# A change to a kernel

A Trainium2 kernel in raw Bass. Each change is traced through the code before it is run; then its result is given, and at the end why.

## The inputs

From the reference program:

~~~python
D_MODEL = 1024
BATCH = 1
SEQ = 1024
DEPTH = 2
DEC_BATCH = 8
DEC_SEQ = 1
PAST_LEN = 4096
PAGE_SIZE = 128
N_AB = (DEPTH + 1) // 2
N_C = DEPTH // 2
SB_HEADS = 8
SB_HEAD_DIM = 64
SB_WIDTH = SB_HEADS * SB_HEAD_DIM
SB_BLOCK = 128
SB_LOGIT_BIAS_INIT = -8.0
GDN_HEADS = 4
GDN_DK = 128
GDN_DV = 128
GDN_WIDTH = GDN_HEADS * GDN_DV
GDN_CONV_DIM = GDN_HEADS * (2 * GDN_DK + GDN_DV)
CONV_W = 4
GDN_CHUNK = 64
AB_SIZES = (SB_WIDTH, SB_WIDTH, SB_WIDTH, SB_WIDTH, GDN_CONV_DIM, GDN_WIDTH, GDN_HEADS, GDN_HEADS)
AB_IN = 4 * SB_WIDTH + GDN_CONV_DIM + GDN_WIDTH + 2 * GDN_HEADS
AB_OUT = SB_WIDTH + GDN_WIDTH
RET_HEADS = 4
RET_DK = D_MODEL // RET_HEADS
RET_DV = 2 * D_MODEL // RET_HEADS
RET_WIDTH = RET_HEADS * RET_DV
RET_CHUNK = 128
ROPE_BASE = 10000.0
C_SIZES = (RET_HEADS * RET_DK, RET_HEADS * RET_DK, RET_WIDTH, RET_WIDTH)
C_IN = 2 * RET_HEADS * RET_DK + 2 * RET_WIDTH
MEM_LEN = 256
XA_HEADS = 4
XA_HEAD_DIM = D_MODEL // XA_HEADS
NORM_EPS = 1e-6
~~~

The reference program's inputs, by name, type and shape:

~~~text
x_prompt: float32 [1, 1024, 1024]
x_sample: float32 [8, 1, 1024]
mem_prompt: float32 [1, 256, 1024]
cache_sb_k: float32 [1, 320, 128, 8, 64]
cache_sb_v: float32 [1, 320, 128, 8, 64]
state_gdn: float32 [1, 8, 4, 128, 128]
state_gdn_conv: float32 [1, 8, 3, 1536]
state_ret: float32 [1, 8, 4, 256, 512]
cache_mem_k: float32 [2, 8, 256, 4, 256]
cache_mem_v: float32 [2, 8, 256, 4, 256]
page_table: int32 [8, 32]
norm_mix_g: float32 [2, 1024]
norm_xa_g: float32 [2, 1024]
w_in_ab: float32 [1, 1024, 4104]
sb_logit_bias: float32 [1, 8]
conv_w_gdn: float32 [1, 4, 1536]
gdn_a_log: float32 [1, 4]
gdn_dt_bias: float32 [1, 4]
gdn_norm_g: float32 [1, 128]
w_out_ab: float32 [1, 1024, 1024]
w_in_c: float32 [1, 1024, 6144]
ret_norm_g: float32 [1, 512]
w_out_c: float32 [1, 2048, 1024]
xa_wq: float32 [2, 1024, 1024]
xa_wk: float32 [2, 1024, 1024]
xa_wv: float32 [2, 1024, 1024]
xa_wo: float32 [2, 1024, 1024]
norm_final_g: float32 [1024]
~~~

## The kernel

This version passes the check below. Parts that the changes do not touch are left out, as marked.

~~~python
import concourse.bass as bass
import numpy as np
from concourse import mybir
from contextlib import ExitStack
from dataclasses import dataclass
D = 1024
T = 1024
S = 8
NT = T + S
MEM = 256
PAST_PAGES = 32
PAGE = 128
N_PHYS = 320
SBH, SBD = 8, 64
GH = 4
# ... lines 16 to 21 left out
NCK = T // CHUNK
EPS = 1e-6
CLIP = 40.0
GDN_SCALE = 128 ** -0.5
AB_Q, AB_K, AB_GATES, AB_V, AB_QKV = 0, 4, 8, 9, 13
# ... lines 27 to 86 left out
    def semaphore(self, name):
        s = self.nc.alloc_semaphore(name)
        self.used = (*self.used, s)
        return s
# ... lines 91 to 114 left out
    def recycle(self, most=100):
        if len(self.used) > most:
            self.nc.all_engine_barrier()
            self.nc.clear_and_free_semaphores(list(self.used))
            self.nc.all_engine_barrier()
            self.used = ()
# ... lines 121 to 145 left out
    nc, ALU, AF, f32, ps = k.nc, k.ALU, k.AF, k.f32, k.ps
    assert n_tiles % 2 == 0
    with ExitStack() as ctx:
        def sem(name):
            return [k.semaphore(k.name(f"{name}{u}")) for u in range(2)]
        raw, loaded, seen = k.raw, k.raw_in, list(k.raw_n)
        stage = ctx.enter_context(nc.sbuf_tensor(k.name("stage"), [128, 2, NT], f32))
        hi_done, lo_done, mm_done, evac_done, stored = (sem(n) for n in ("w_hi_done", "w_lo_done", "mm_done", "evac_done",
                                                                        "stored"))
        def acc(u):
            return ps[:, 3 * u:3 * u + NCH, 0:CH]
        block = ctx.enter_context(nc.Block())
# ... lines 158 to 179 left out
        def _(pool):
            beside(pool, stored)
        @block.vector
        def _(dve):
            def body(i, first, us):
                for u in us:
                    dve.wait_ge(loaded[u], 16 * (i + 1) + 16 * seen[u])
                    if not first:
                        dve.wait_ge(mm_done[u], i)
                    dve.tensor_copy(w_hi[:, u, :], raw[:, u, :]).then_inc(hi_done[u], 1)
                    dve.wait_ge(hi_done[u], i + 1)
                    dve.tensor_tensor(w_lo[:, u, :], raw[:, u, :], w_hi[:, u, :].bitcast(f32),
                                      ALU.subtract).then_inc(lo_done[u], 1)
            seq(dve, n_tiles, body)
        @block.scalar
        def _(act):
            def evacuate(i, u, first, func):
                act.wait_ge(mm_done[u], i + 1)
                if not first:
                    act.wait_ge(stored[u], 16 * i)
                act.activation(stage[:, u, :].rearrange("p (c n) -> p c n", c=NCH), acc(u), func).then_inc(evac_done[u], 1)
            done = 0
            for tiles, func in funcs:
                pairs = (done + tiles) // 2
                if done == 0:
                    for u in range(2):
                        evacuate(0, u, True, func)
                with act.Fori(max(done // 2, 1), pairs) as i:
                    for u in range(2):
                        evacuate(i, u, False, func)
                done += tiles
        @block.tensor
        def _(pe):
            def body(i, first, us):
                for u in us:
                    pe.wait_ge(lo_done[u], i + 1)
                    if not first:
                        pe.wait_ge(evac_done[u], i)
                    for c in range(NCH):
                        for kt in range(KT):
                            o, a, b = ps[:, 3 * u + c, 0:CH], kt * 128, kt * 128 + 128
                            h, l = hi[:, kt, c * CH:c * CH + CH], lo[:, kt, c * CH:c * CH + CH]
                            pe.matmul(o, w_hi[:, u, a:b], h, start=(kt == 0), stop=False)
                            pe.matmul(o, w_hi[:, u, a:b], l, start=False, stop=False)
                            last = pe.matmul(o, w_lo[:, u, a:b], h, start=False, stop=(kt == KT - 1))
                    last.then_inc(mm_done[u], 1)
            seq(pe, n_tiles, body)
# ... lines 227 to 235 left out
def chain(k, passes, hi, lo, final=None, ready=False, next_weights=None, then=None):
    k.recycle()
    nc, ALU, AF, f32, f32r, ps = k.nc, k.ALU, k.AF, k.f32, k.f32r, k.ps
# ... lines 239 to 241 left out
    N = PASS * len(passes)
# ... lines 243 to 250 left out
    with ExitStack() as ctx:
        def sb(name, shape, dt=f32):
            return ctx.enter_context(nc.sbuf_tensor(k.name(name), shape, dt))
        def sem(name):
            return k.semaphore(k.name(name))
        raw, loaded, w_seen = k.raw, k.raw_in, list(k.raw_n)
# ... lines 257 to 262 left out
        stored = [sem(f"stored{u}") for u in range(4)]
# ... lines 264 to 298 left out
        block = ctx.enter_context(nc.Block())
# ... lines 300 to 406 left out
        def _(pool):
            for m in range(1, KT * len(passes)):
                split_low(pool, m).then_inc(lo_done, 1)
# ... lines 410 to 505 left out
def sb_prompt(k, ab, og, cache_k, cache_v, keep):
    k.recycle()
    nc, ALU, AF, f32, f32r, ps = k.nc, k.ALU, k.AF, k.f32, k.f32r, k.ps
# ... lines 509 to 517 left out
    pt, bias_all, qbc, pa, osT, raw, vt = keep.pt, keep.bias_all, keep.qbc, keep.a, keep.osT, keep.kq_raw, keep.vt
# ... lines 519 to 522 left out
        _, c, i = SB_STEPS[t % NS]
        return max(0, 128 * i - 512 * c)
    def top(t):
        _, c, i = SB_STEPS[t % NS]
# ... lines 527 to 532 left out
        p, u, _, _ = step(t)
        return bias_all[:, 2 * p + u:2 * p + u + 1]
    with ExitStack() as ctx:
        def sb(name, shape, dt=f32):
            return ctx.enter_context(nc.sbuf_tensor(k.name(name), shape, dt))
        def sem(name):
            return k.semaphore(k.name(name))
# ... lines 540 to 557 left out
        z_done, zc_done, e_done, l_done, sp_done = (sem(x) for x in ("z", "zc", "e", "l", "sp"))
        acc_done, sum_done, a_done, av_done, og_done, stored, zeroed = (
            sem(x) for x in ("acc", "sum", "a", "av", "og", "stored", "zeroed"))
# ... lines 561 to 565 left out
        block = ctx.enter_context(nc.Block())
# ... lines 567 to 887 left out
        def _(pool):
            pool.memset(zeros[:, :], 0.0).then_inc(zeroed, 1)
            pool.wait_ge(zeroed, 1)
            def later(t):
                n0 = n0_of(t)
                pool.wait_ge(sp_done, t + 1)
                if t >= 2:
                    pool.wait_ge(sum_done, t - 1)
                new, old, x = acc[:, t % 4], acc[:, (t - 2) % 4], sp_[:, t % 3]
                n1 = 512 if top(t) else n0_of(t - 2)
                if n0 < n1:
                    last_op = pool.tensor_tensor(new[:, n0:n0 + 128], x[:, n0:n0 + 128], zeros[:, :], ALU.add)
                if not top(t):
                    pool.wait_ge(acc_done, accs(t - 1))
                    last_op = pool.tensor_tensor(new[:, n1:512], old[:, n1:512], x[:, n1:512], ALU.add)
                last_op.then_inc(acc_done, 1)
            for t in range(NT_):
                if not last_block(t):
                    later(t)
HEAD_MEM, HEAD_Q = 32, 4
HEAD_ORDER = tuple(("mem", n) for n in range(24)) + tuple(("q", n) for n in range(HEAD_Q)) + tuple(
    ("mem", n) for n in range(24, HEAD_MEM))
def head(k, x_t, mem_t, tables, w_ab, w_mem, gains, g_col, hi, lo, ab, mem_kv, keep):
    k.recycle()
    nc, ALU, AF, f32, f32r, ps = k.nc, k.ALU, k.AF, k.f32, k.f32r, k.ps
    N = len(HEAD_ORDER)
    RAW, W, ST = 3, 3, 2
# ... lines 915 to 917 left out
    with ExitStack() as ctx:
        def sb(name, shape, dt=f32):
            return ctx.enter_context(nc.sbuf_tensor(k.name(name), shape, dt))
        def sem(name):
            return k.semaphore(k.name(name))
        x = sb("layer0_in", [128, KT, NT])
        mem, m_hi, m_lo = keep.qbc[:, :, 0:MEM], sb("mem_hi", [128, KT, MEM], f32r), sb("mem_lo", [128, KT, MEM], f32r)
        raw = keep.kq_raw[:, :, :, :].rearrange("p u j n -> p (u j) n")
# ... lines 926 to 929 left out
        x_in = [sem(f"x_in{kt}") for kt in range(KT)]
        loaded = [sem(f"hd_loaded{u}") for u in range(RAW)]
# ... lines 932 to 936 left out
        block = ctx.enter_context(nc.Block())
# ... lines 938 to 1076 left out
TILES_A = 24
# ... lines 1078 to 1084 left out
def sample_buffers(k, ctx):
    nc, f32 = k.nc, k.f32
    def sb(name, shape, dt=f32):
        return ctx.enter_context(nc.sbuf_tensor(k.name(name), shape, dt))
# ... lines 1089 to 1100 left out
def weave(k, w_ab, hi, lo, ab, cache_k, cache_v, page_table, bias, keep):
    k.recycle(0)
    nc, ALU, AF, f32, f32r, ps = k.nc, k.ALU, k.AF, k.f32, k.f32r, k.ps
# ... lines 1104 to 1107 left out
    NE = AB_V - AB_K
    N = NE + TILES_A
    SUMB, CB, OB = 6, 6, 7
    pt, bias_all, qbc, a, osT = keep.pt, keep.bias_all, keep.qbc, keep.a, keep.osT
    with ExitStack() as ctx:
        def sb(name, shape, dt=f32):
            return ctx.enter_context(nc.sbuf_tensor(k.name(name), shape, dt))
        def sem(name):
            return k.semaphore(k.name(name))
        raw = sb("wv_raw", [128, 3, KT * 128])
# ... lines 1118 to 1125 left out
        loaded = [sem(f"w_loaded{n}") for n in range(3)]
        hi_done, lo_done, mm_done, evac_done = sem("w_hi"), sem("w_lo"), sem("mm"), sem("evac")
        stored = [sem(f"w_stored{n}") for n in range(2)]
# ... lines 1129 to 1133 left out
        block = ctx.enter_context(nc.Block())
# ... lines 1135 to 1155 left out
        def _(pool):
            pool.wait_ge(pt_in, 16)
            for s in range(NW):
                for j in range(NJ):
                    if NJ * s + j >= 2:
                        pool.wait_ge(pv_done, NJ * s + j - 1)
                    pages(pool, cache_v, vp, v_in, s, j)
# ... lines 1163 to 1204 left out
        def _(dve):
# ... lines 1206 to 1231 left out
            def sums(s):
# ... lines 1233 to 1279 left out
        def _(act):
            def q_copy(s):
                act.wait_ge(q_rows, s + 1)
                act.copy(qbc[:, s, :], ps[:, 6 + s % 2, :]).then_inc(q_copied, 1)
            def softplus(s):
                act.wait_ge(zc_done, s + 1)
                act.activation(zc[:, :], zc[:, :], AF.Exp).then_inc(e_done, 1)
                act.wait_ge(e_done, s + 1)
                act.activation(zc[:, :], zc[:, :], AF.Ln, bias=k.c("ones")[:, 0:1]).then_inc(l_done, 1)
            def weights(s):
# ... lines 1290 to 1292 left out
                act.activation(a[:, :], zc[:, :], AF.Exp).then_inc(a_done, 1)
            def column(s):
                act.wait_ge(col_done, s + 1)
                act.copy(osT[:, :, s:s + 1], ps[:, CB, W:W + 4].rearrange("p (f o) -> p f o", o=1)).then_inc(os_done, 1)
            def evacuate(n):
                act.wait_ge(mm_done, n + 1)
                if n >= 2:
                    act.wait_ge(stored[n % 2], 16 * (n // 2))
# ... lines 1301 to 1303 left out
                act.dma_start(ab[tile_of(n)], stage[:, n % 2, :]).then_inc(stored[n % 2], 16)
# ... lines 1305 to 1323 left out
            for u in range(2):
                act.wait_ge(stored[u], 16 * len(range(u, N, 2)))
        @block.tensor
        def _(pe):
            def rows(s):
                if s >= 2:
                    pe.wait_ge(q_copied, s - 1)
                for f in range(4):
                    last = pe.matmul(ps[:, 6 + s % 2, f * 128:f * 128 + 128],
                                     qs[:, f, s:s + 1].broadcast_to((128, 128)), k.c("ident"), start=True, stop=True)
                last.then_inc(q_rows, 1)
            def sums(s):
                pe.wait_ge(sp_done, s + 1)
# ... lines 1337 to 1378 left out
            for n in range(NE):
                for c in range(NCH):
                    chunk(n, c)
                if n < 3:
                    rows(2 + 2 * n)
                    rows(3 + 2 * n)
            pe.wait_ge(q_copied, S)
            sums(0)
            for s in range(NW):
                for j in range(NJ):
                    for unit in units_at(NJ * s + j):
                        chunk(NE + unit // NCH, unit % NCH)
                    if j == 0 and s >= 1:
                        columns(s - 1)
                    if j == NJ - 1:
# ... lines 1394 to 1404 stand in the diff
            return ctx.enter_context(nc.sbuf_tensor(k.name(name), shape, f32))
        def sem(name):
            return k.semaphore(k.name(name))
        x = sb("conv_x", [128, N, TAPS - 1 + NT])
        new, buf = sb("conv_new", [128, N, S]), sb("conv_buf", [128, N, S, TAPS - 1])
        w = sb("conv_w", [128, N, TAPS])
        diag = sb("taps", [128, GH, TAPS, 128])
        acc = sb("conv_acc", [128, 2, T])
# ... lines 1413 to 1428 stand in the diff
        def conv_banks(i):
# ... lines 1430 to 1440 stand in the diff
            sp.wait_ge(tail_done, 1)
            sp.dma_start(conv_s.rearrange("t p s j -> p t s j"), tail[:, :, :, :]).then_inc(tail_stored, 16)
            sp.wait_ge(silu_v_done, GH)
            sp.wait_ge(silu_s_done, 1)
# ... lines 1445 to 1457 stand in the diff
                for j in range(TAPS):
                    last = pool.tensor_tensor(diag[:, i, j, :], k.c("ident"),
                                              w[:, NQK + i, j:j + 1].broadcast_to((128, 128)), ALU.mult)
# ... lines 1461 to 1466 stand in the diff
                pe.wait_ge(x_in[t // GROUP], 16)
                pe.wait_ge(diag_done, i + 1)
                if i >= 2:
                    pe.wait_ge(silu_v_done, i - 1)
                for b in range(HALVES):
                    for j in range(TAPS):
# ... lines 1473 to 1480 stand in the diff
                    pe.wait_ge(log_done, t - 1)
                for c in range(NCH):
                    last = pe.matmul(sums(t)[:, c], k.c("ones"), x[:, t, c * CH:c * CH + CH], start=True, stop=True)
# ... lines 1484 to 1489 stand in the diff
                dve.wait_ge(small_in, 32)
                for j in range(TAPS):
                    src = buf[:, :, :, j] if j < TAPS - 1 else new[:, :, :]
                    ws = w[:, :, j:j + 1].broadcast_to((128, N, S))
                    if j == 0:
                        dve.tensor_tensor(acc_s[:, :, :], src, ws, ALU.mult).then_inc(chain_s, 1)
# ... lines 1496 to 1499 left out
                    dve.tensor_tensor(acc_s[:, :, :], acc_s[:, :, :], term[:, :, :], ALU.add).then_inc(chain_s, 1)
                dve.tensor_copy(tail[:, :, :, 0:TAPS - 2], buf[:, :, :, 1:TAPS - 1])
                dve.tensor_copy(tail[:, :, :, TAPS - 2], new[:, :, :]).then_inc(tail_done, 1)
            for t in range(NQK):
                dve.wait_ge(x_in[t // GROUP], 16)
                if t >= 2:
                    dve.wait_ge(silu_done, t - 1)
                a = acc[:, t % 2, :]
                dve.tensor_scalar(a, x[:, t, 0:T], w[:, t, 0:1], None, ALU.mult).then_inc(chain, 1)
                for j in range(1, TAPS):
# ... lines 1510 to 1528 stand in the diff
                if t == 1:
                    act.wait_ge(chain_s, 2 * TAPS - 1)
                    act.activation(y[:, :, T:NT], acc_s[:, :, :], AF.Silu).then_inc(silu_s_done, 1)
                    act.wait_ge(silu_s_done, 1)
                    square(0)
                if t:
                    square(t)
                if t % 2:
                    i = t // 2
# ... lines 1538 to 1543 stand in the diff
                act.wait_ge(ss_done, t + 1)
                if t >= 2:
                    act.wait_ge(y_done, t - 1)
# ... lines 1547 to 1553 stand in the diff
        def sb(name, shape):
            return ctx.enter_context(nc.sbuf_tensor(k.name(name), shape, f32))
        beta = sb("beta", [128, NCK + 1, GH])
# ... lines 1557 to 1680 stand in the diff
    assert NCK == 2 * GH
    NP = 2 * GH
    NI = NCK // 2
    LEVELS = 7
    with ExitStack() as ctx:
        def sb(name, shape):
            return ctx.enter_context(nc.sbuf_tensor(k.name(name), shape, f32))
        def sem(name):
            return k.semaphore(k.name(name))
# ... lines 1690 to 1695 left out
        loaded, v_in, clip_done, exp_done, dec_done = (sem(n) for n in ("loaded", "v_in", "clip", "exp", "dec"))
# ... lines 1697 to 1699 left out
        kt_done, vt_done, kbe_done, kd_done, vb_done, w_done, u_done, wc_done, uc_done, er_done, qe_done = (
# ... lines 1701 to 1703 left out
        se = sb("state_decayed", [128, GH, 128])
# ... lines 1705 to 1708 left out
        st = sb("sample_states", [128, GH, S, 128])
        qkv = sb("sample_qkv", [128, 3 * GH, S])
        kbs, vbs = sb("sample_k_scaled", [128, GH, S]), sb("sample_v_scaled", [128, GH, S])
        s_done, ws_done, vn_done, ds_done, se_done, o_done, p_stored = (
            sem(n) for n in ("s", "ws", "vn", "ds", "se", "o", "p_st"))
        sq_done, ss_done, log_done, r_done, y_done, out_done = (sem(n) for n in ("sq", "ss", "log", "r", "y", "out"))
        qkv_in, scaled_done, decayed, rows_done, st_done, so_done, st_stored = (
            sem(n) for n in ("qkv_in", "scaled", "decayed", "rows", "st", "so", "st_st"))
        st_in = [sem(f"st_in{h}") for h in range(GH)]
        out_stored, gate_in = ([sem(f"{n}{u}") for u in range(2)] for n in ("out_st", "gate_in"))
        ROWS_BANK = (6, 6, 0, 2)
# ... lines 1720 to 1726 left out
        def sums(c):
# ... lines 1728 to 1760 left out
        block = ctx.enter_context(nc.Block())
        @block.sync
        def _(sp):
# ... lines 1764 to 1769 left out
            def load_states(h):
                sp.dma_start(st[:, h], state_in[:, h].rearrange("s p n -> p s n")).then_inc(st_in[h], 16)
# ... lines 1772 to 1777 left out
            def store_states(h):
                sp.wait_ge(st_done, 2 * h + 2)
                sp.dma_start(state_s[:, h].rearrange("s p n -> p s n"), st[:, h]).then_inc(st_stored, 16)
# ... lines 1781 to 1783 left out
            sp.dma_start(qkv[:, :, :], conv[:, :, T:NT].rearrange("t p n -> p t n")).then_inc(qkv_in, 16)
# ... lines 1785 to 1825 left out
        def _(dve):
# ... lines 1827 to 1833 left out
                dve.tensor_tensor(dec[:, :, :], dec[:, :, :], mask(k.c("tri")), ALU.mult).then_inc(dec_done, 1)
# ... lines 1835 to 1842 left out
            def new_states(h):
                dve.wait_ge(rows_done, h + 1)
                dve.wait_ge(decayed, h + 1)
                for n in range(S):
                    rows = ps[:, ROWS_BANK[h] + n // 4, n % 4 * 128:n % 4 * 128 + 128]
# ... lines 1848 to 1904 left out
                            dve.tensor_tensor(t_[:, j, :], half_mask(k.c("ident")), m1[:, j, :],
                                              ALU.subtract).then_inc(t_done, 1)
# ... lines 1907 to 1916 left out
                            dve.tensor_tensor(tt[:, j, :], half_mask(k.c("ident")), half_bank(2, half),
                                              ALU.subtract).then_inc(tt_done, 1)
# ... lines 1919 to 2214 left out
def cross_attend(k, xq, kv, kv0, mem_k, mem_v, s0, og, layer):
    k.recycle()
    nc, ALU, AF, f32, ps = k.nc, k.ALU, k.AF, k.f32, k.ps
# ... lines 2218 to 2229 left out
    with ExitStack() as ctx:
        def sb(name, shape):
            return ctx.enter_context(nc.sbuf_tensor(k.name(name), shape, f32))
        def sem(name):
            return k.semaphore(k.name(name))
# ... lines 2235 to 2240 left out
        head_in, stored = ([sem(f"{n}{u}") for u in range(2)] for n in ("head_in", "stored"))
        (vt_done, v_done, s_done, mx_done, nmx_done, e_done, rs_done, p_done, t_done, pt_done, o_done, oc_done) = (
            sem(n) for n in ("vt", "v", "s", "mx", "nmx", "e", "rs", "p", "t", "pt", "o", "oc"))
# ... lines 2244 to 2260 left out
        block = ctx.enter_context(nc.Block())
# ... lines 2262 to 2344 left out
            def rows(s):
                if s == 0:
                    pe.wait_ge(q_in, 16)
                else:
                    pe.wait_ge(dot_done, s)
                for f in range(KT):
                    last = pe.matmul(ps[:, 6 + f // 4, f % 4 * 128:f % 4 * 128 + 128],
                                     qs[:, f, s:s + 1].broadcast_to((128, 128)), k.c("ident"), start=True, stop=True)
                last.then_inc(rows_done, 1)
# ... lines 2354 to 2515 left out
def first_rotation(k, pool, stored, cc, rope, tiles):
    cs, x, t, qk = tiles
    table, x_in, parts, rotated = (k.semaphore(k.name(n)) for n in ("table", "rot_in", "rot_products", "rotated"))
# ... lines 2519 to 2530 left out
def retention(k, cc, og, gains, ret_const, state_in, state_p, state_s, tiles):
    k.recycle(40)
    nc, ALU, AF, f32, ps = k.nc, k.ALU, k.AF, k.f32, k.ps
    G = RH * NCK
    DV = 4
    NV, NG, NSL = 3, 3, 2
# ... lines 2537 to 2549 left out
    with ExitStack() as ctx:
        def sb(name, shape, dt=f32):
            return ctx.enter_context(nc.sbuf_tensor(k.name(name), shape, dt))
        def sem(name):
            return k.semaphore(k.name(name))
# ... lines 2555 to 2569 left out
        sel = sb("rs_sel", [128, 2, S, 128], k.f32r)
# ... lines 2571 to 2582 left out
            sem(n) for n in ("rows", "scaled", "new", "so", "so_rows", "so_all", "so_copied"))
        zeroed, vr_done, vr_hi_done, vr_lo_done, sel_done, ks_done, qz_done = (
            sem(n) for n in ("zeroed", "vr", "vr_hi", "vr_lo", "sel", "ks", "qz"))
        x_in, parts, rotated = sem("rot_in"), sem("rot_products"), sem("rotated")
# ... lines 2587 to 2597 left out
        block = ctx.enter_context(nc.Block())
        @block.sync
        def _(sp):
# ... lines 2601 to 2606 left out
            def gates(g):
                h, c, cols = at(g)
                if g >= NG:
                    sp.wait_ge(gr_done, index["o", g - NG] + 1)
                sp.dma_start(gate[:, g % NG], cc[C_Z + 4 * h:C_Z + 4 * h + 4, :, cols].rearrange("t p n -> p t n")
                             ).then_inc(gate_in[g % NG], 16)
# ... lines 2613 to 2662 left out
        def _(pe):
# ... lines 2664 to 2670 left out
            def rows(g):
                h, c, cols = at(g)
                if g == 0:
                    pe.wait_ge(vr_hi_done, RH)
                    pe.wait_ge(vr_lo_done, RH)
                if c == 0:
                    pe.wait_ge(sel_done, h + 1)
                if g >= 1:
                    pe.wait_ge(new_done, 2 * g)
                pe.matmul(ps[:, 7, :], sel[:, h % 2, c, :], v_hi[:, :], start=True, stop=False)
                pe.matmul(ps[:, 7, :], sel[:, h % 2, c, :], v_lo[:, :], start=False, stop=True).then_inc(rows_done, 1)
# ... lines 2682 to 2894 left out
        def _(act):
# ... lines 2896 to 2943 left out
            for h in range(RH):
                a = 32 * h
                act.copy(v_hi[a:a + S, :], ps[a:a + S, 7, :]).then_inc(vr_hi_done, 1)
# ... lines 2947 to 2966 left out
        def _(pool):
            def scaled_gate(item):
                i, w = index[item], width(item)
                pool.wait_ge(r_done, i + 1)
                if item[0] == "o":
                    pool.wait_ge(gate_in[item[1] % NG], 16 * (item[1] // NG + 1))
# ... lines 2973 to 2979 left out
            def load(h, j):
# ... lines 2981 to 2984 left out
                pool.dma_start(x[:, :, :], cc[t0:t0 + 2].rearrange("t p n -> p t n")).then_inc(x_in, 16)
            load(1, 0)
            for g in range(G):
# ... lines 2988 to 2990 left out
                if h < RH:
                    for i in ROTATE_AT[g % NCK]:
# ... lines 2993 to 2997 left out
                        pool.wait_ge(x_in, 16 * (2 * h - 1 + i // 4))
# ... lines 2999 to 3015 left out
G_MIX, G_XA, G_FINAL, G_GDN, G_RET, G_W = 0, 16, 32, 40, 41, 45
def trunk_program(nc, ins, outs, upto=99):
# ... lines 3018 to 3022 left out
    def name(x):
        count[0] += 1
        return f"{x}_{count[0]}"
    k.name = name
    with ExitStack() as ctx:
        def scratch(n, shape):
            return nc.dram_tensor(n, shape, f32, kind="Internal").ap()
        ab = scratch("ab", (AB_TILES, 128, NT))
        cc = scratch("cc", (C_TILES, 128, NT))
        og = scratch("og", (16, 128, NT))
        xq = scratch("xq", (KT, 128, NT))
        conv = scratch("conv", (12, 128, NT))
        k.ps = ctx.enter_context(nc.psum_tensor("ps", [128, 8, 512], f32))
        consts = ctx.enter_context(nc.sbuf_tensor("consts_sb", [128, CONST_W], f32))
        sb_mask = ctx.enter_context(nc.sbuf_tensor("sb_mask_sb", [128, 128], f32))
        gains = ctx.enter_context(nc.sbuf_tensor("gains_sb", [128, G_W], f32))
# ... lines 3039 to 3045 left out
        with ExitStack() as stack:
            keep = sample_buffers(k, stack)
            a, b = halves(NT)
            with a as hi, b as lo:
                head(k, ins["x_t"], ins["mem_t"], ((gains[:, :], ins["gains"]), (consts[:, :], ins["consts"]),
                                                   (sb_mask[:, :], ins["sb_mask"])),
                     ins["w_ab"], ins["w_mem"], gains, G_MIX, hi, lo, ab, outs["mem_kv_t"], keep)
                weave(k, ins["w_ab"], hi, lo, ab, ins["cache_k"], ins["cache_v"], ins["page_table"], ins["sb_bias"], keep)
            sb_prompt(k, ab, og, ins["cache_k"], ins["cache_v"], keep)
        x = ctx.enter_context(nc.sbuf_tensor("residual", [128, KT, NT], f32))
        k.x, k.sumsq = x, ctx.enter_context(nc.sbuf_tensor("sumsq", [128, NT], f32))
        k.raw, k.raw_n = ctx.enter_context(nc.sbuf_tensor("w_raw", [128, 2, KT * 128], f32)), [0, 0]
        k.raw_in, k.cached_early = ([nc.alloc_semaphore(f"{n}{u}") for u in range(2)] for n in ("raw_in", "cached_early"))
        k.y_in, k.y_n = [nc.alloc_semaphore(f"in_raw{kt}") for kt in range(KT)], [0] * KT
# ... lines 3060 to 3067 stand in the diff
        if upto < 5:
            return
        k.y = ctx.enter_context(nc.sbuf_tensor("in_raw", [128, KT, CH], f32))
        with nc.sbuf_tensor("w_halves", [128, 2 * KT * KT * 128], k.f32r) as k.w_halves:
            pass
        k.w_words = ctx.enter_context(nc.sbuf_tensor("w_words", [128, 2 * KT * KT * 128], f32))
# ... lines 3074 to 3077 left out
        def queries(layer):
            return Pass(ins["w_xq"], KT * layer, norm=(gains, G_XA + KT * layer), out=xq)
        def attention_next(layer):
            return {"next_weights": (ins["w_xo"], KT * layer),
# ... lines 3082 to 3092 left out
        with a as hi, b as lo:
            chain(k, (attended(0), Pass(ins["w_c"], 0, norm=(gains, G_MIX + KT), out=cc)), hi, lo, ready=True,
                  next_weights=(ins["w_c"], KT))
# ... lines 3096 to 3119 left out
def kernel(**inputs):
# ... lines 3121 to 3124 left out
    ins = {n: nc.dram_tensor(f"in_{n}", arrays[n].shape, mybir.dt.from_np(arrays[n].dtype), kind="ExternalInput").ap()
           for n in INPUTS}
    outs = {n: nc.dram_tensor(f"out_{n}", shape, mybir.dt.float32, kind="ExternalOutput").ap()
# ... lines 3128 to 3132 left out
def layout(inputs):
# ... lines 3134 to 3137 left out
    gates = np.concatenate([ga, gb, np.zeros((D, 120), w.dtype)], axis=1)
# ... lines 3139 to 3153 left out
    cols = [i["norm_mix_g"].reshape(16, 128), i["norm_xa_g"].reshape(16, 128), i["norm_final_g"].reshape(8, 128),
            i["gdn_norm_g"].reshape(1, 128), i["ret_norm_g"].reshape(4, 128)]
# ... lines 3156 to 3169 left out
def unpack(got):
# ... lines 3171 to 3174 left out
    conv_s = got["conv_s"].reshape(1536, S, 3).transpose(1, 2, 0)[None]
# ... lines 3176 to 3183 left out
~~~

## The check

Each version is built for the chip and then run in the instruction-level simulator with its race detector on. The run must end, and the outputs must be finite and agree with the reference within bounds. A version can fail by a data race, a semaphore race, a deadlock, NaN or inf, wrong values, a read of memory that it has not written, or a refusal by the build. The simulator fills memory that was never written with NaN and refuses most reads of bytes that still belong to an earlier tile.

## Change 1, to the kernel above

~~~diff
--- before.py
+++ after.py
@@ -1394,11 +1394,10 @@
                         sums(s + 1)
                     values(s, j)
             columns(NW - 1)
-def gdn_front(k, ab, conv, conv_w, conv_buf, conv_s):
+def gdn_front(k, ab, conv, conv_w, conv_buf, conv_s, a_log, dt_bias, beta, cols, gs, gc_rows):
     k.recycle()
     nc, ALU, AF, f32, ps = k.nc, k.ALU, k.AF, k.f32, k.ps
     N, NQK, TAPS, GROUP = 3 * GH, 2 * GH, 4, 2
-    OUTS = 4
     HALVES = T // 512
     with ExitStack() as ctx:
         def sb(name, shape):
@@ -1413,16 +1412,35 @@
         term, acc_s = sb("conv_term", [128, N, S]), sb("conv_acc_s", [128, N, S])
         y = sb("silu", [128, N, NT])
         tail = sb("conv_tail", [128, N, S, TAPS - 1])
-        r, out = sb("l2_r", [128, 2, NT]), sb("l2_out", [128, OUTS, NT])
+        r = sb("l2_r", [128, 2, NT])
         x_in = [sem(f"x_in{g}") for g in range(N // GROUP)]
         w_in, small_in, zeroed, diag_done, chain, conv_done, pe_conv_done, chain_s, tail_done = (
             sem(n) for n in ("w_in", "small_in", "zeroed", "diag", "chain", "conv", "pe_conv", "chain_s", "tail"))
         silu_done, silu_v_done, silu_s_done, sq_done, ss_done, log_done, r_done, y_done, v_stored, tail_stored = (
             sem(n) for n in ("silu", "silu_v", "silu_s", "sq", "ss", "log", "r", "y", "v_st", "tail_st"))
-        stored = [sem(f"st{u}") for u in range(OUTS)]
+        stored = sem("st")
+        NG, NTT = NCK * GH, NCK + 1
+        raw = sb("gates_raw", [8, NT])
+        al, db = sb("a_log_rows", [128, GH]), sb("dt_rows", [128, GH])
+        gt = sb("gates", [128, NTT, 8])
+        gx, e, u, ln_u, rest, ru, g = (sb(n, [128, NTT, GH]) for n in ("sx", "se", "su", "sl", "sd", "sr", "sg"))
+        eg_s = sb("eg_s", [S, GH])
+        last_less = sb("last_less", [128, NG])
+        sel = sb("sel", [S, 2, GH, S])
+        (gates_in, rows_in, gt_zeroed, transposed, gt_done, gx_done, clip_done, e_done, u_done, ru_done, rest_done, rest2_done,
+         ln_done, log1p_done, sp_done, al_done, g_done, sums_done, row_done, row_copied, c0_done, c1_done, c2_done,
+         c3_done, c1b_done, beta_done, eg_done, sel_done, sel_sum, gs_done) = (
+            sem(n) for n in ("gates_in", "rows_in", "gt_zeroed", "transposed", "gt", "x", "clip", "e", "u", "ru", "rest", "rest2",
+                             "ln", "log1p", "sp", "al", "g", "sums", "row", "row_copied", "c0", "c1", "c2", "c3",
+                             "c1b", "beta", "eg", "sel", "sel_sum", "gs"))
+        rows = lambda v: v[:, None, :].broadcast_to((128, NTT, GH))
+        flat = lambda v: v[:, 0:NCK, :].rearrange("p t h -> p (t h)")
+        turned, g_sums, g_totals = ps[:, 7, 0:8 * NTT], ps[:, 7, 128:128 + NG], ps[:, 7, 192:192 + NG]
+        selected = ps[:, 7, 256:256 + 2 * GH * S]
+        ROWS_AT = ((0, 1, 2), (3, 4, 5), (6, 7), ())
         block = ctx.enter_context(nc.Block())
-        order = [g for pair in zip(range(NQK // GROUP), range(NQK // GROUP, N // GROUP)) for g in pair]
-        order += [g for g in range(N // GROUP) if g not in order]
+        order = [m for pair in zip(range(NQK // GROUP), range(NQK // GROUP, N // GROUP)) for m in pair]
+        order += [m for m in range(N // GROUP) if m not in order]
         def sums(t):
             b = 4 if t % 2 == 0 else 0
             return ps[:, b:b + NCH, 0:CH]
@@ -1430,11 +1448,14 @@
             return ps[:, 2 * (i % 2):2 * (i % 2) + HALVES, :]
         @block.sync
         def _(sp):
+            sp.dma_start(raw[:, :], ab[AB_GATES][0:8, :]).then_inc(gates_in, 16)
+            sp.dma_start(al[:, :], a_log.broadcast_to((128, GH))).then_inc(rows_in, 16)
+            sp.dma_start(db[:, :], dt_bias.broadcast_to((128, GH))).then_inc(rows_in, 16)
             sp.dma_start(w[:, :, :], conv_w).then_inc(w_in, 16)
-            for n, g in enumerate(order):
-                a = AB_QKV + GROUP * g
-                sp.dma_start(x[:, GROUP * g:GROUP * g + GROUP, TAPS - 1:TAPS - 1 + T],
-                             ab[a:a + GROUP, :, 0:T].rearrange("t p n -> p t n")).then_inc(x_in[g], 16)
+            for n, m in enumerate(order):
+                a = AB_QKV + GROUP * m
+                sp.dma_start(x[:, GROUP * m:GROUP * m + GROUP, TAPS - 1:TAPS - 1 + T],
+                             ab[a:a + GROUP, :, 0:T].rearrange("t p n -> p t n")).then_inc(x_in[m], 16)
                 if n == 2:
                     sp.dma_start(new[:, :, :], ab[AB_QKV:AB_QKV + N, :, T:NT].rearrange("t p n -> p t n")).then_inc(small_in, 16)
                     sp.dma_start(buf[:, :, :, :], conv_buf.rearrange("t p s j -> p t s j")).then_inc(small_in, 16)
@@ -1445,13 +1466,13 @@
             sp.dma_start(conv[NQK:N].rearrange("t p n -> p t n"), y[:, NQK:N, :]).then_inc(v_stored, 16)
             for t in range(NQK):
                 sp.wait_ge(y_done, t + 1)
-                sp.dma_start(conv[t], out[:, t % OUTS, :]).then_inc(stored[t % OUTS], 16)
-            for u in range(OUTS):
-                sp.wait_ge(stored[u], 16 * (NQK // OUTS))
+                sp.dma_start(conv[t], y[:, t, :]).then_inc(stored, 16)
+            sp.wait_ge(stored, 16 * NQK)
             sp.wait_ge(v_stored, 16)
             sp.wait_ge(tail_stored, 16)
         @block.gpsimd
         def _(pool):
+            pool.memset(gt[:, NCK, :], 0.0).then_inc(gt_zeroed, 1)
             pool.memset(x[:, :, 0:TAPS - 1], 0.0).then_inc(zeroed, 1)
             pool.wait_ge(w_in, 16)
             for i in range(GH):
@@ -1461,6 +1482,23 @@
                 last.then_inc(diag_done, 1)
         @block.tensor
         def _(pe):
+            def chunk_rows(n):
+                if n >= 3:
+                    pe.wait_ge(row_copied, n - 2)
+                for j in range(4):
+                    a = 4 * n + j
+                    last = pe.matmul(ps[:, 4 + n % 3, 128 * j:128 * j + 128],
+                                     g[:, a // GH, a % GH:a % GH + 1].broadcast_to((128, 128)), k.c("tri"),
+                                     start=True, stop=True)
+                last.then_inc(row_done, 1)
+            pe.wait_ge(gates_in, 16)
+            for t in range(NTT):
+                n = min(128, NT - 128 * t)
+                last = pe.transpose(turned[0:n, 8 * t:8 * t + 8], raw[:, 128 * t:128 * t + n], k.c("ident")[0:8, 0:8])
+            last.then_inc(transposed, 1)
+            pe.wait_ge(g_done, 1)
+            pe.matmul(g_sums, k.c("tri"), flat(g), start=True, stop=True)
+            pe.matmul(g_totals, k.c("ones"), flat(g), start=True, stop=True).then_inc(sums_done, 1)
             pe.wait_ge(zeroed, 1)
             for i in range(GH):
                 t = NQK + i
@@ -1473,8 +1511,15 @@
                         last = pe.matmul(ps[:, 2 * (i % 2) + b, :], diag[:, i, j, :], x[:, t, 512 * b + j:512 * b + j + 512],
                                          start=(j == 0), stop=(j == TAPS - 1))
                 last.then_inc(pe_conv_done, 1)
+                for n in ROWS_AT[i]:
+                    chunk_rows(n)
+            pe.wait_ge(sel_done, 2)
+            pe.matmul(selected, k.c("ones")[0:S, :], sel[:, :, :, :].rearrange("s a h t -> s (a h t)"),
+                      start=True, stop=True).then_inc(sel_sum, 1)
             for t in range(NQK):
                 pe.wait_ge(sq_done, t + 1)
+                if t == 0:
+                    pe.wait_ge(row_copied, NG // 4)
                 if t == 1:
                     pe.wait_ge(silu_v_done, GH)
                 if t >= 2:
@@ -1484,6 +1529,47 @@
                 last.then_inc(ss_done, 1)
         @block.vector
         def _(dve):
+            def gates():
+                dve.wait_ge(transposed, 1)
+                dve.wait_ge(gt_zeroed, 1)
+                dve.tensor_copy(gt[:, 0:NCK, :], turned[:, 0:8 * NCK].rearrange("p (t h) -> p t h", h=8)).then_inc(gt_done, 1)
+                dve.tensor_copy(gt[0:S, NCK, :], turned[0:S, 8 * NCK:8 * NCK + 8]).then_inc(gt_done, 1)
+                dve.wait_ge(gt_done, 2)
+                dve.wait_ge(rows_in, 32)
+                dve.tensor_tensor(gx[:, :, :], gt[:, :, 0:GH], rows(db), ALU.add).then_inc(gx_done, 1)
+                dve.wait_ge(gx_done, 1)
+                dve.tensor_scalar(e[:, :, :], gx[:, :, :], CLIP, None, ALU.min).then_inc(clip_done, 1)
+                dve.wait_ge(e_done, 1)
+                dve.tensor_scalar(u[:, :, :], e[:, :, :], 1.0, None, ALU.add).then_inc(u_done, 1)
+                dve.wait_ge(u_done, 1)
+                dve.scalar_tensor_tensor(rest[:, :, :], u[:, :, :], -1.0, e[:, :, :], ALU.add, ALU.subtract).then_inc(rest_done, 1)
+                dve.reciprocal(ru[:, :, :], u[:, :, :]).then_inc(ru_done, 1)
+                dve.wait_ge(rest_done, 1)
+                dve.wait_ge(ru_done, 1)
+                dve.tensor_tensor(rest[:, :, :], rest[:, :, :], ru[:, :, :], ALU.mult).then_inc(rest2_done, 1)
+                dve.wait_ge(rest2_done, 1)
+                dve.wait_ge(ln_done, 1)
+                dve.tensor_tensor(ln_u[:, :, :], ln_u[:, :, :], rest[:, :, :], ALU.subtract).then_inc(log1p_done, 1)
+                dve.wait_ge(log1p_done, 1)
+                dve.tensor_tensor(gx[:, :, :], gx[:, :, :], ln_u[:, :, :], ALU.max).then_inc(sp_done, 1)
+                dve.wait_ge(sp_done, 1)
+                dve.wait_ge(al_done, 1)
+                dve.scalar_tensor_tensor(g[:, :, :], gx[:, :, :], -1.0, rows(al), ALU.mult, ALU.mult).then_inc(g_done, 1)
+            def chunk_sums():
+                dve.wait_ge(sums_done, 1)
+                dve.tensor_copy(cols[:, 0, :], g_sums).then_inc(c0_done, 1)
+                dve.wait_ge(c0_done, 1)
+                dve.tensor_tensor(last_less[:, :], g_totals, cols[:, 0, :], ALU.subtract).then_inc(c2_done, 1)
+            def sample_gates():
+                dve.wait_ge(eg_done, 1)
+                dve.wait_ge(beta_done, 1)
+                eye = k.c("ident")[0:S, None, 0:S].broadcast_to((S, GH, S))
+                dve.tensor_tensor(sel[:, 0], eye, eg_s[:, :, None].broadcast_to((S, GH, S)), ALU.mult).then_inc(sel_done, 1)
+                dve.tensor_tensor(sel[:, 1], eye, beta[0:S, NCK, :, None].broadcast_to((S, GH, S)),
+                                  ALU.mult).then_inc(sel_done, 1)
+                dve.wait_ge(c1_done, 1)
+                dve.tensor_tensor(cols[:, 1, :], cols[:, 1, :], flat(beta), ALU.mult).then_inc(c1b_done, 1)
+            gates()
             dve.wait_ge(zeroed, 1)
             dve.wait_ge(w_in, 16)
             def samples():
@@ -1510,19 +1596,39 @@
                     dve.wait_ge(chain, (TAPS - 1) * t + j)
                     dve.scalar_tensor_tensor(a, x[:, t, j:j + T], w[:, t, j:j + 1], a, ALU.mult,
                                              ALU.add).then_inc(chain if j < TAPS - 1 else conv_done, 1)
+                if t == 0:
+                    chunk_sums()
                 if t == 1:
                     samples()
+                if t == 2:
+                    sample_gates()
+            dve.wait_ge(sel_sum, 1)
+            dve.tensor_copy(gs[:, :, :], selected.rearrange("p (a n) -> p a n", a=2)).then_inc(gs_done, 1)
             for t in range(NQK):
                 dve.wait_ge(r_done, t + 1)
-                if t >= OUTS:
-                    dve.wait_ge(stored[t % OUTS], 16 * (t // OUTS))
-                dve.scalar_tensor_tensor(out[:, t % OUTS, :], y[:, t, :], GDN_SCALE if t < GH else 1.0, r[:, t % 2, :],
+                dve.scalar_tensor_tensor(y[:, t, :], y[:, t, :], GDN_SCALE if t < GH else 1.0, r[:, t % 2, :],
                                          ALU.mult, ALU.mult).then_inc(y_done, 1)
         @block.scalar
         def _(act):
             def square(t):
                 act.wait_ge(silu_done, t + 1)
                 act.activation(x[:, t, 0:NT], y[:, t, :], AF.Square).then_inc(sq_done, 1)
+            act.preload_act_table_set("natural_log_exp_and_others")
+            act.wait_ge(rows_in, 32)
+            act.activation(al[:, :], al[:, :], AF.Exp).then_inc(al_done, 1)
+            act.wait_ge(clip_done, 1)
+            act.activation(e[:, :, :], e[:, :, :], AF.Exp).then_inc(e_done, 1)
+            act.wait_ge(u_done, 1)
+            act.activation(ln_u[:, :, :], u[:, :, :], AF.Ln).then_inc(ln_done, 1)
+            act.wait_ge(g_done, 1)
+            act.activation(eg_s[:, :], g[0:S, NCK, :], AF.Exp).then_inc(eg_done, 1)
+            act.wait_ge(c0_done, 1)
+            act.activation(cols[:, 1, :], cols[:, 0, :], AF.Exp).then_inc(c1_done, 1)
+            act.wait_ge(c2_done, 1)
+            act.activation(cols[:, 3, :], g_totals, AF.Exp).then_inc(c3_done, 1)
+            act.activation(cols[:, 2, :], last_less[:, :], AF.Exp).then_inc(c3_done, 1)
+            act.wait_ge(gt_done, 2)
+            act.activation(beta[:, :, :], gt[:, :, GH:8], AF.Sigmoid).then_inc(beta_done, 1)
             for t in range(NQK):
                 act.wait_ge(conv_done, t + 1)
                 act.activation(y[:, t, 0:T], acc[:, t % 2, :], AF.Silu).then_inc(silu_done, 1)
@@ -1538,6 +1644,10 @@
                     act.wait_ge(pe_conv_done, i + 1)
                     act.activation(y[:, NQK + i, 0:T].rearrange("p (b n) -> p b n", b=HALVES), conv_banks(i),
                                    AF.Silu).then_inc(silu_v_done, 1)
+                    for n in ROWS_AT[i]:
+                        act.wait_ge(row_done, n + 1)
+                        act.copy(gc_rows[:, 4 * n:4 * n + 4, :].rearrange("p a n -> p (a n)"),
+                                 ps[:, 4 + n % 3, :]).then_inc(row_copied, 1)
             act.preload_act_table_set("natural_log_exp_and_others")
             for t in range(NQK):
                 rr = r[:, t % 2, :]
@@ -1547,7 +1657,7 @@
                 act.activation(rr.rearrange("p (c n) -> p c n", c=NCH), sums(t), AF.Ln, bias=k.c("eps")).then_inc(log_done, 1)
                 act.wait_ge(log_done, t + 1)
                 act.activation(rr, rr, AF.Exp, scale=-0.5).then_inc(r_done, 1)
-def gdn(k, ab, conv, og, gains, a_log, dt_bias, state_in, state_p, state_s, copies, next_weights):
+def gdn(k, ab, conv, conv_ends, og, gains, a_log, dt_bias, state_in, state_p, state_s, copies, next_weights):
     nc, ALU, AF, f32, ps = k.nc, k.ALU, k.AF, k.f32, k.ps
     NG = NCK * GH
     with ExitStack() as ctx:
@@ -1557,124 +1667,8 @@
         cols = sb("cols", [128, 4, NG])
         gs = sb("gs", [128, 2, GH * S])
         with nc.sbuf_tensor(k.name("gc_rows"), [128, NG, 128], f32) as gc_rows:
-            gdn_gates(k, ab, a_log, dt_bias, beta, cols, gs, gc_rows)
+            gdn_front(k, ab, conv, *conv_ends, a_log, dt_bias, beta, cols, gs, gc_rows)
             gdn_delta(k, conv, og, gains, ab, beta, cols, gs, gc_rows, state_in, state_p, state_s, copies, next_weights)
-def gdn_gates(k, ab, a_log, dt_bias, beta, cols, gs, gc_rows):
-    k.recycle()
-    nc, ALU, AF, f32, ps = k.nc, k.ALU, k.AF, k.f32, k.ps
-    NG, NTT = NCK * GH, NCK + 1
-    with ExitStack() as ctx:
-        def sb(name, shape):
-            return ctx.enter_context(nc.sbuf_tensor(k.name(name), shape, f32))
-        def sem(name):
-            return k.semaphore(k.name(name))
-        raw = sb("gates_raw", [8, NT])
-        al, db = sb("a_log_rows", [128, GH]), sb("dt_rows", [128, GH])
-        gt = sb("gates", [128, NTT, 8])
-        x, e, u, ln_u, rest, ru, g = (sb(n, [128, NTT, GH]) for n in ("sx", "se", "su", "sl", "sd", "sr", "sg"))
-        eg_s = sb("eg_s", [S, GH])
-        last_less = sb("last_less", [128, NG])
-        sel = sb("sel", [S, 2, GH, S])
-        (gates_in, loaded, zeroed, transposed, gt_done, x_done, clip_done, e_done, u_done, ru_done, rest_done, rest2_done,
-         ln_done, log1p_done, sp_done, al_done, g_done, sums_done, row_done, row_copied, c0_done, c1_done, c2_done,
-         c3_done, c1b_done, beta_done, eg_done, sel_done, sel_sum, gs_done) = (
-            sem(n) for n in ("gates_in", "loaded", "zeroed", "transposed", "gt", "x", "clip", "e", "u", "ru", "rest", "rest2",
-                             "ln", "log1p", "sp", "al", "g", "sums", "row", "row_copied", "c0", "c1", "c2", "c3",
-                             "c1b", "beta", "eg", "sel", "sel_sum", "gs"))
-        block = ctx.enter_context(nc.Block())
-        rows = lambda v: v[:, None, :].broadcast_to((128, NTT, GH))
-        flat = lambda v: v[:, 0:NCK, :].rearrange("p t h -> p (t h)")
-        @block.sync
-        def _(sp):
-            sp.dma_start(raw[:, :], ab[AB_GATES][0:8, :]).then_inc(gates_in, 16)
-            sp.dma_start(al[:, :], a_log.broadcast_to((128, GH))).then_inc(loaded, 16)
-            sp.dma_start(db[:, :], dt_bias.broadcast_to((128, GH))).then_inc(loaded, 16)
-        @block.gpsimd
-        def _(pool):
-            pool.memset(gt[:, NCK, :], 0.0).then_inc(zeroed, 1)
-        @block.tensor
-        def _(pe):
-            pe.wait_ge(gates_in, 16)
-            for t in range(NTT):
-                n = min(128, NT - 128 * t)
-                last = pe.transpose(ps[0:n, 0, 8 * t:8 * t + 8], raw[:, 128 * t:128 * t + n], k.c("ident")[0:8, 0:8])
-            last.then_inc(transposed, 1)
-            pe.wait_ge(g_done, 1)
-            pe.matmul(ps[:, 1, 0:NG], k.c("tri"), flat(g), start=True, stop=True)
-            pe.matmul(ps[:, 2, 0:NG], k.c("ones"), flat(g), start=True, stop=True).then_inc(sums_done, 1)
-            for n in range(NG):
-                if n >= 16 and n % 4 == 0:
-                    pe.wait_ge(row_copied, n // 4 - 3)
-                last = pe.matmul(ps[:, 4 + n // 4 % 4, n % 4 * 128:n % 4 * 128 + 128],
-                                 g[:, n // GH, n % GH:n % GH + 1].broadcast_to((128, 128)), k.c("tri"),
-                                 start=True, stop=True)
-                if n % 4 == 3:
-                    last.then_inc(row_done, 1)
-            pe.wait_ge(sel_done, 2)
-            pe.matmul(ps[:, 3, 0:2 * GH * S], k.c("ones")[0:S, :], sel[:, :, :, :].rearrange("s a h t -> s (a h t)"),
-                      start=True, stop=True).then_inc(sel_sum, 1)
-        @block.vector
-        def _(dve):
-            dve.wait_ge(transposed, 1)
-            dve.wait_ge(zeroed, 1)
-            dve.tensor_copy(gt[:, 0:NCK, :], ps[:, 0, 0:8 * NCK].rearrange("p (t h) -> p t h", h=8)).then_inc(gt_done, 1)
-            dve.tensor_copy(gt[0:S, NCK, :], ps[0:S, 0, 8 * NCK:8 * NCK + 8]).then_inc(gt_done, 1)
-            dve.wait_ge(gt_done, 2)
-            dve.wait_ge(loaded, 32)
-            dve.tensor_tensor(x[:, :, :], gt[:, :, 0:GH], rows(db), ALU.add).then_inc(x_done, 1)
-            dve.wait_ge(x_done, 1)
-            dve.tensor_scalar(e[:, :, :], x[:, :, :], CLIP, None, ALU.min).then_inc(clip_done, 1)
-            dve.wait_ge(e_done, 1)
-            dve.tensor_scalar(u[:, :, :], e[:, :, :], 1.0, None, ALU.add).then_inc(u_done, 1)
-            dve.wait_ge(u_done, 1)
-            dve.scalar_tensor_tensor(rest[:, :, :], u[:, :, :], -1.0, e[:, :, :], ALU.add, ALU.subtract).then_inc(rest_done, 1)
-            dve.reciprocal(ru[:, :, :], u[:, :, :]).then_inc(ru_done, 1)
-            dve.wait_ge(rest_done, 1)
-            dve.wait_ge(ru_done, 1)
-            dve.tensor_tensor(rest[:, :, :], rest[:, :, :], ru[:, :, :], ALU.mult).then_inc(rest2_done, 1)
-            dve.wait_ge(rest2_done, 1)
-            dve.wait_ge(ln_done, 1)
-            dve.tensor_tensor(ln_u[:, :, :], ln_u[:, :, :], rest[:, :, :], ALU.subtract).then_inc(log1p_done, 1)
-            dve.wait_ge(log1p_done, 1)
-            dve.tensor_tensor(x[:, :, :], x[:, :, :], ln_u[:, :, :], ALU.max).then_inc(sp_done, 1)
-            dve.wait_ge(sp_done, 1)
-            dve.wait_ge(al_done, 1)
-            dve.scalar_tensor_tensor(g[:, :, :], x[:, :, :], -1.0, rows(al), ALU.mult, ALU.mult).then_inc(g_done, 1)
-            dve.wait_ge(sums_done, 1)
-            dve.tensor_copy(cols[:, 0, :], ps[:, 1, 0:NG]).then_inc(c0_done, 1)
-            dve.wait_ge(c0_done, 1)
-            dve.tensor_tensor(last_less[:, :], ps[:, 2, 0:NG], cols[:, 0, :], ALU.subtract).then_inc(c2_done, 1)
-            dve.wait_ge(eg_done, 1)
-            dve.wait_ge(beta_done, 1)
-            eye = k.c("ident")[0:S, None, 0:S].broadcast_to((S, GH, S))
-            dve.tensor_tensor(sel[:, 0], eye, eg_s[:, :, None].broadcast_to((S, GH, S)), ALU.mult).then_inc(sel_done, 1)
-            dve.tensor_tensor(sel[:, 1], eye, beta[0:S, NCK, :, None].broadcast_to((S, GH, S)),
-                              ALU.mult).then_inc(sel_done, 1)
-            dve.wait_ge(c1_done, 1)
-            dve.tensor_tensor(cols[:, 1, :], cols[:, 1, :], flat(beta), ALU.mult).then_inc(c1b_done, 1)
-            dve.wait_ge(sel_sum, 1)
-            dve.tensor_copy(gs[:, :, :], ps[:, 3, 0:2 * GH * S].rearrange("p (a n) -> p a n", a=2)).then_inc(gs_done, 1)
-        @block.scalar
-        def _(act):
-            act.wait_ge(loaded, 32)
-            act.activation(al[:, :], al[:, :], AF.Exp).then_inc(al_done, 1)
-            act.wait_ge(clip_done, 1)
-            act.activation(e[:, :, :], e[:, :, :], AF.Exp).then_inc(e_done, 1)
-            act.wait_ge(u_done, 1)
-            act.activation(ln_u[:, :, :], u[:, :, :], AF.Ln).then_inc(ln_done, 1)
-            act.wait_ge(gt_done, 2)
-            act.activation(beta[:, :, :], gt[:, :, GH:8], AF.Sigmoid).then_inc(beta_done, 1)
-            act.wait_ge(g_done, 1)
-            act.activation(eg_s[:, :], g[0:S, NCK, :], AF.Exp).then_inc(eg_done, 1)
-            act.wait_ge(c0_done, 1)
-            act.activation(cols[:, 1, :], cols[:, 0, :], AF.Exp).then_inc(c1_done, 1)
-            act.wait_ge(c2_done, 1)
-            act.activation(cols[:, 2, :], last_less[:, :], AF.Exp).then_inc(c3_done, 1)
-            act.activation(cols[:, 3, :], ps[:, 2, 0:NG], AF.Exp).then_inc(c3_done, 1)
-            for n in range(NG // 4):
-                act.wait_ge(row_done, n + 1)
-                act.copy(gc_rows[:, 4 * n:4 * n + 4, :].rearrange("p a n -> p (a n)"),
-                         ps[:, 4 + n % 4, :]).then_inc(row_copied, 1)
 def gdn_delta(k, conv, og, gains, ab, beta, cols, gs, gc_rows, state_in, state_p, state_s, copies, next_weights):
     k.recycle()
     nc, ALU, AF, f32, ps = k.nc, k.ALU, k.AF, k.f32, k.ps
@@ -3060,8 +3054,7 @@
         k.head0_in = nc.alloc_semaphore("head0_in")
         if upto < 4:
             return
-        gdn_front(k, ab, conv, ins["conv_w"], ins["gdn_conv"], outs["conv_s"])
-        gdn(k, ab, conv, og, gains, ins["a_log"], ins["dt_bias"], ins["gdn_state"], outs["gdn_p"], outs["gdn_s"], [
+        gdn(k, ab, conv, (ins["conv_w"], ins["gdn_conv"], outs["conv_s"]), og, gains, ins["a_log"], ins["dt_bias"], ins["gdn_state"], outs["gdn_p"], outs["gdn_s"], [
             (x[:, :, :], ins["x_t"].rearrange("t p n -> p t n")),
             (outs["sb_k_t"], ab[AB_K:AB_K + 4]), (outs["sb_v_t"], ab[AB_V:AB_V + 4]),
             (outs["conv_p"], ab[AB_QKV:AB_QKV + 12, :, T - 3:T])], (ins["w_oab"], 0))
~~~

### Trace

1. Hunks in order.
 - `gdn_front` signature: takes `a_log, dt_bias, beta, cols, gs, gc_rows`; `OUTS` goes.
 - Tiles: `out` (4 x NT) goes, `stored` becomes one semaphore; the gate tiles (`raw`, `al`, `db`, `gt`, `gx`...`g`, `sel`), 30 semaphores and bank 7 views `turned`, `g_sums`, `g_totals`, `selected` arrive; the loop variable `g` becomes `m`.
 - SP: three gate loads; stores read `y[:, t, :]`.
 - Pool: memset of `gt[:, NCK, :]`.
 - PE: transposes, sums, `chunk_rows` in banks 4 to 6, `selected`.
 - DVE: `gates`, `chunk_sums`, `sample_gates`, the `gs` copy; the normalisation works in place on `y`.
 - ACT: gate activations first, row copies after each `silu_v_done`.
 - `gdn` calls the merged function; `gdn_gates` and the separate front call go.

2. Constants and views. `assert NCK == 2 * GH` gives NCK = 8, so NG = 32 and NTT = 9. In bank 7, `turned` has columns 0 to 71, `g_sums` 128 to 159, `g_totals` 192 to 223, `selected` 256 to 319. They are disjoint and inside 512. With NT = 1032 and CH at most 512, NCH is at least 3; `ps[:, 3 * u:3 * u + NCH, 0:CH]` for two units would overlap with 4, so NCH = 3. `sums(t)` therefore uses banks 4 to 6 or 0 to 2, and conv uses 0 to 3. Bank 7 belongs to the gates alone.

3. Does sharing bank 7 lose data? Each matmul there is a single `start=True, stop=True`. The Trainium skill's PSUM page says that `first_mm` clears bits over the bank and not data. Nothing accumulates across these views, so `g_sums` survives the `g_totals` matmul.

4. Can two engines meet in bank 7? PE transposes signal `transposed`; DVE's two copies finish before `gt_done` 2, and PE writes the sums only after `g_done`, which follows those copies. DVE reads `g_sums` and `g_totals` after `sums_done`. ACT reads `g_totals` after `c2_done`, which marks the end of DVE's second read. DVE does not touch bank 7 again before `sel_sum`.

5. The subtle pair is ACT's read of `g_totals` against PE's write of `selected`. PE waits `sel_done` 2; DVE increments that after `dve.wait_ge(beta_done, 1)`; ACT's beta activation comes after both `c3_done` activations. The PSUM page calls ScalarE's queue strict FIFO, and the beta increment belongs to a later instruction of that queue. Moving beta to the end is what makes this chain hold.

6. Row banks, by hand. n = 0, 1, 2 go to banks 4, 5, 6 with no wait. n = 3 returns to bank 4 after `row_copied` 1; n = 4 to bank 5 after 2; n = 5 to bank 6 after 3. n = 6 to bank 4 waits for 4, which is the copy of row group 3; n = 7 to bank 5 waits for 5. ACT waits `row_done` n + 1 each time. `ROWS_AT` covers 0 to 7 once, 32 rows. Before `sums(0)` uses banks 4 to 6, PE waits `row_copied` for NG // 4 = 8. No row bank is overwritten early.

7. Could the new order lock up?
 - ACT opens by waiting for `rows_in`, then `clip_done`, `u_done`, `g_done`: DVE's `gates()` supplies the last three and needs `e_done`, `ln_done`, `al_done` back, in the same order as ACT issues them.
 - ACT then blocks at `c0_done`. DVE reaches `chunk_sums` after t = 0; t = 0 and t = 1 do not wait for `silu_done`, and `sums_done` comes from PE before any conv.
 - At t = 2 DVE waits `silu_done` 1, which ACT gives after its gates. `sample_gates` at the end of t = 2 needs `eg_done`, `beta_done`, `c1_done`, all issued by ACT before its first Silu.

8. PE against ACT. PE at i = 1 blocks in `chunk_rows(3)` for `row_copied` 1; ACT copies group 0 at t = 1 after `pe_conv_done` 1, already incremented at i = 0. i = 2 needs `silu_v_done` 1 and then `row_copied` 4 and 5, given at ACT t = 3 after `pe_conv_done` 2. i = 3 has no rows and waits `silu_v_done` 2. ACT at t = 5 copies groups 6 and 7; at t = 7 it needs `pe_conv_done` 4, which PE reaches without anything further. `sel_done` 2 comes from DVE t = 2. No cycle.

9. In-place `y`. Who else uses `y[:, t, :]` when DVE rewrites it? ACT's Silu wrote it and `square(t)` read it. DVE waits `r_done` t + 1, which follows `log_done`, `ss_done` and `sq_done` of that t, so the square is complete. The sample columns come from `silu_s_done`, waited by ACT before the squares. Output and first input have the same access pattern, so no shifted overlap arises. SP reads after `y_done` t + 1 and no later write to that slice exists, so the removed `stored` waits guarded only the deleted `out` ring. The `v_stored` DMA reads tiles 8 to 11, disjoint.

10. The shared `stored` semaphore: eight DMAs add 16 each, and the only wait is for 16 * 8 = 128, the full total. The DMA page warns about waits that partial completions can fill; the full total cannot be met early. `rows_in` at 32 of two DMAs is the same case.

11. First reads. `gt[:, 8, :]` is memset by Pool and DVE waits `gt_zeroed` before overwriting partitions 0 to 7; ACT's beta read follows `gt_done` 2, hence also the memset. `turned` is read only at partitions 0 to 7 for the ninth tile, where n = 8 was written. `g` is written whole. Pool touches only SBUF.

12. RAW on one engine: `gx`, `clip`, `u`, `rest`, `ru`, `ln_u`, `cols` each have a wait between producer and consumer on DVE. `cols[:, 1, :]` is scaled after `c1_done` and `beta_done`.

13. Names and arguments: `conv_ends` unpacks to three, filling the ten arguments after `k, ab` correctly. `g` is now the tile, and `order` loops use `m`; `x_in[t // GROUP]` still matches `x_in[m]`. `u`, `e` are shadowed only in comprehensions.

14. Space. `out` frees 16512 bytes. Added: 4128 for `raw`, 1728 for the other gate tiles, 17296 for `beta`, `cols`, `gs`, `gc_rows`. The front grows by 6640, to 150656 bytes. With residual 33024, sumsq 4128, w_raw 8192, sb_mask 512 and gains 180 that is 196692 of about 212992, leaving 16300 for `consts`, whose `CONST_W` is left out. Semaphores: 6 + 9 + 10 + 1 + 30 = 56 on top of at most 100 kept by `recycle`.

15. Weighing. The riskiest new access is PE's `selected` write into bank 7, which also holds ACT's `g_totals`; `dve.wait_ge(beta_done, 1)` ahead of the `sel_done` increments closes it. The in-place `y` closes with `r_done`. The remaining doubt is the unseen size of `consts`. The forecast is that the version passes.

Verdict before the run: it passes the check (chance of passing: 88 in 100).

### Result

The version passed the check. It also gave the right result on a Trainium2 chip.

## Why change 1 passed

A near version failed with a data race:

~~~text
PsumBankConflict: PSUM bank conflict (core 0): DVE READ(ps) and the earlier Activation READ(ps) both use PSUM bank 7, partitions 0-31, and nothing orders them: the earlier instruction is Activation instruction #508 and engine DVE is only synchronized with Activation instructions through #506.
Prior Instruction I-15842 : ACT Activation wait:S[sums_238]>=1 out=[dt.float32@cols_167_set+96:[[128, 128], [1, 32]]] in=[dt.float32@ps_set+3776:[[4096, 128], [1, 32]], 0, 1, 0] func=ActivationFunctionType.Exp  update:S[c3_244]++1
[cut]
~~~

From that version to this one:

~~~diff
--- before.py
+++ after.py
@@ -1623,9 +1623,8 @@
             act.wait_ge(g_done, 1)
             act.activation(eg_s[:, :], g[0:S, NCK, :], AF.Exp).then_inc(eg_done, 1)
-            act.wait_ge(sums_done, 1)
-            act.activation(cols[:, 3, :], g_totals, AF.Exp).then_inc(c3_done, 1)
             act.wait_ge(c0_done, 1)
             act.activation(cols[:, 1, :], cols[:, 0, :], AF.Exp).then_inc(c1_done, 1)
             act.wait_ge(c2_done, 1)
+            act.activation(cols[:, 3, :], g_totals, AF.Exp).then_inc(c3_done, 1)
             act.activation(cols[:, 2, :], last_less[:, :], AF.Exp).then_inc(c3_done, 1)
             act.wait_ge(gt_done, 2)
~~~

The easiest place to break is PSUM bank 7, where ACT and DVE both read the gate sums after one PE increment. In this version ACT reads `g_totals` only after `act.wait_ge(c2_done, 1)`. DVE increments that on its subtraction, its second read of the gate sums. DVE's next read there follows `sel_sum`, reached through `sel_done`, which comes after DVE waits `beta_done`, an increment later in ACT's queue than the `g_totals` read.

The near version let ACT read `g_totals` after `act.wait_ge(sums_done, 1)`, while DVE in `chunk_sums` waits for the same `sums_done`. The message names that ACT instruction: output `cols_167_set+96` is `cols[:, 3, :]`, and input `ps_set+3776` is 7 * 512 + 192, the start of `g_totals`. Its DVE side is cut; likely the copy of `g_sums`, since DVE had by then waited on ACT only for `e_done`, `ln_done` and `al_done`, so #506 is likely the `Ln` and the `eg_s` Exp lies between.

The rule comes from the message, and the PSUM page agrees: two engines on one bank and 32-partition quadrant at the same time collide, reads against reads included, even at disjoint columns. This version also gave the right result on the chip; the near version on a chip is not run.

The trace in hindsight. The forecast was right. Step 4 decided it: "ACT reads `g_totals` after `c2_done`, which marks the end of DVE's second read" is the order whose absence the near version's message reports. Step 5 closes the later PE write and, with step 4, DVE's next read.

Step 7 is false in "in the same order as ACT issues them", said of `e_done`, `ln_done`, `al_done`: ACT issues `al_done` first, then `e_done`, then `ln_done`. No lock-up follows, as the `al` Exp needs only `rows_in`. Step 13's "`u`, `e` are shadowed only in comprehensions" is off as well: no printed comprehension of the new `gdn_front` binds `u` or `e`, and the one that shares a tile's name is the `g` of `x_in`, which is harmless.

Step 14's total, 196692 with 16300 left, recounts correctly but stops at `CONST_W`, which is left out; the result settles that the build found the space. Step 15 ranked the `selected` write highest; the near version failed at the ACT and DVE reads instead, already closed in step 4.

To carry over. When small matmul results are packed into one PSUM bank, check every pair of engines that touch the bank, two readers at disjoint columns included. A shared wait on the producer's semaphore does not order the readers against each other.
